# A change to a kernel

A Trainium2 kernel in Tile. Each change is traced through the code before it is run; then its result is given, and at the end why.

## The inputs

From the reference program:

~~~python
D_MODEL = 1024
BATCH = 1
SEQ = 256
DEPTH = 2
CHUNK = 64
HEAD_DIM = 128
MIX_WIDTH = D_MODEL
RET_WIDTH = MIX_WIDTH // 2
SB_WIDTH = MIX_WIDTH - RET_WIDTH
N_RET_HEADS = RET_WIDTH // HEAD_DIM
N_SB_HEADS = SB_WIDTH // HEAD_DIM
D_FF = ((8 * D_MODEL // 3 + 255) // 256) * 256
SB_BLOCK = 128
ROPE_BASE = 10000.0
EPS = 1e-6
IN_WIDTHS = (RET_WIDTH, RET_WIDTH, RET_WIDTH, RET_WIDTH, SB_WIDTH, SB_WIDTH, SB_WIDTH)
IN_WIDTH = sum(IN_WIDTHS)
IN_SPLITS = tuple(int(c) for c in np.cumsum(IN_WIDTHS)[:-1])
GRID_W = 64
CTX_LEN = 256
N_MOD = 9
D_FF_2 = int(math.ceil(8 * D_MODEL / 3 / 128)) * 128
FFN_RES = 0.5
NEG_INF = -1e30
A_WIDTH = D_MODEL // 4
A_HEADS = 4
A_HEAD_DIM = A_WIDTH // A_HEADS
CHUNK_2 = 128
B_WIDTH = D_MODEL // 2
B_HEADS = 4
B_V_DIM = B_WIDTH // B_HEADS
B_QK_DIM = B_V_DIM // 2
C_WIDTH = D_MODEL // 4
C_HEAD_DIM = 64
C_HEADS = C_WIDTH // C_HEAD_DIM
C_KV_HEADS = 2
C_GROUP = C_HEADS // C_KV_HEADS
WINDOW = 128
BLK = 128
W_UV_A = 2 * A_WIDTH
def setup_inputs(seed=0):
    out = dict(first_inputs(seed))
    for name, value in second_inputs(seed + 1).items():
        if name != "x":
            out[name + "_2"] = value
    return out
def setup_inputs(seed=0):
    import zlib
    import numpy as np
    out = dict(_drawn_inputs(seed))
    spreads = {}
    factors = {'ret_norm_g': 5.776,
     'sb_norm_g': 3.325,
     'norm2_g': 3.087,
     'final_g': 2.813,
     'norm_pre_2': 4.546,
     'norm_post_2': 5.186,
     'gmlp_v_gain_2': 25.357,
     'gmlp_b_s_2': 73.425,
     'diff_subln_2': 200.0,
     'swa_sink_2': 8.0}
    for name, (base, spread) in spreads.items():
        noise = np.random.default_rng([zlib.crc32(name.encode()), seed]).standard_normal(out[name].shape)
        drawn = base * np.exp(spread * noise) if base else spread * noise
        out[name] = __import__('jax').numpy.asarray(drawn.astype(out[name].dtype))
    for name, factor in factors.items():
        out[name] = (out[name] * factor).astype(out[name].dtype)
    return out
~~~

## The kernel

This version passes the check below. Parts that the changes do not touch are left out, as marked.

~~~python
import math
from contextlib import ExitStack
import numpy as np
import concourse.bass as bass
import concourse.tile as tile
from concourse import mybir
from concourse._compat import with_exitstack
F32 = mybir.dt.float32
F32R = mybir.dt.float32r
I32 = mybir.dt.int32
AF = mybir.ActivationFunctionType
ALU = mybir.AluOpType
AX = mybir.AxisListType
PSUM = bass.MemoryType.PSUM
P = 128
D = 1024
S = 256
KT = D // P
DEPTH = 2
DFF = 2816
NJ = DFF // P
EPS = 1e-6
NMOD = 9
IN1 = 3584
GC = 256
GW = 1024
R_SLOTS = 5
RAW_SLOTS = 3
LOOK = 12000.0
DIST = 2
# ... lines 31 to 37 stand in the diff
N_BASE = 256
C_COS1 = 0
C_SIN1 = 256
N_ROPE1 = 512
C_TRI = 0
C_VALID = 128
C_NEG = 256
C_ONED = 384
N_SB1 = 512
C_COS2 = 0
C_SIN2 = 256
C_ROT2 = 512
C_BAND = 640
N_C2 = 1152
N_DEC = 4 * 384
TABLES = (("base", N_BASE), ("rope1", N_ROPE1), ("sb1", N_SB1), ("c2", N_C2), ("dec", N_DEC))
def const_tables():
    f = np.float32
    t = {n: np.zeros((P, w), f) for n, w in TABLES}
    base, rope1, sb1, c2, dec = (t[n] for n, _ in TABLES)
# ... lines 58 to 75 left out
    ang2 = np.concatenate([ar, ar, ac, ac], axis=1).T
    c2[:, C_COS2:C_COS2 + S] = np.tile(np.cos(ang2), (2, 1))
    c2[:, C_SIN2:C_SIN2 + S] = np.tile(np.sin(ang2), (2, 1))
    for m in range(P):
        if (m // 16) % 2 == 0:
            c2[m + 16, C_ROT2 + m] = -1.0
        else:
            c2[m - 16, C_ROT2 + m] = 1.0
    k = np.arange(S)[None, :]
    for b in range(2):
        q = b * P + i[:, None]
        c2[:, C_BAND + b * S:C_BAND + (b + 1) * S] = np.where(np.abs(q - k) <= 128, 0.0, -1e30)
# ... lines 88 to 101 left out
class Unit:
    def __init__(self, pe, fn, grans, deps, stream):
        self.pe, self.fn, self.grans, self.deps, self.stream = pe, fn, grans, deps, stream
        self.start = self.end = None
class Stream(list):
    __hash__ = object.__hash__
    def __init__(self, name, prio):
        super().__init__()
        self.name, self.prio = name, prio
    def add(self, pe, fn, grans=(), deps=()):
        u = Unit(pe, fn, tuple(grans), tuple(deps), self)
        for g in u.grans:
            g.left += 1
        self.append(u)
        return u
def plan(streams, r_slots):
    pos = {s: 0 for s in streams}
    t = 0.0
    order, grans = [], []
# ... lines 121 to 124 left out
    while any(pos[s] < len(s) for s in streams):
        best = None
        for s in streams:
# ... lines 128 to 132 left out
            for d, lat in u.deps:
# ... lines 134 to 136 left out
                start = max(start, d.end + lat)
# ... lines 138 to 141 left out
            for g in u.grans:
                if g.idx is None:
                    j = len(grans) + n_new - r_slots
# ... lines 145 to 159 left out
        assert best is not None, [(s.name, pos[s], len(s)) for s in streams]
        _, s, u, start = best
        pos[s] += 1
        for g in u.grans:
            if g.idx is None:
                g.idx = len(grans)
# ... lines 166 to 169 left out
                gready.append(avail)
                gfree.append(None)
                g.start = start
                left[g.idx] = g.left
                grans.append(g)
# ... lines 175 to 177 left out
        for g in u.grans:
# ... lines 179 to 181 left out
        order.append(u)
    return order, grans
@with_exitstack
def tile_two_blocks(ctx: ExitStack, tc, io, out):
    nc = tc.nc
    V, A, PE, G = nc.vector, nc.scalar, nc.tensor, nc.gpsimd
    ctx.enter_context(tc.manual_schedule())
    cpool = ctx.enter_context(tc.tile_pool(name="cpool", bufs=1))
    raw_p = ctx.enter_context(tc.tile_pool(name="raw_p", bufs=RAW_SLOTS))
    hl_p = ctx.enter_context(tc.tile_pool(name="hl_p", bufs=R_SLOTS))
    wk = ctx.enter_context(tc.tile_pool(name="wk", bufs=1))
    sm = ctx.enter_context(tc.tile_pool(name="sm", bufs=4))
    ps_mm = ctx.enter_context(tc.tile_pool(name="ps_mm", bufs=8, space=PSUM))
    cst = cpool.tile([P, N_BASE], F32, name="cst")
    ident = cst[:, C_ID:C_ID + 128]
    onec = cst[:, C_ONE:C_ONE + 128]
    dr = ctx.enter_context(tc.tile_pool(name="dr", bufs=1, space=bass.MemoryType.DRAM))
    res = [wk.tile([P, 2, D], F32, name=f"res{c}") for c in range(2)]
    X, H = 0, 1
    vecs = cpool.tile([P, 320], F32, name="vecs")
    V_N1, V_N2, V_FIN, V_RET, V_SB, V_SUB = 0, 16, 32, 40, 48, 56
    V_C, V_PRE, V_POST, V_BM = 58, 74, 122, 170
    sc = cpool.tile([P, 2, KT], F32, name="sc")
    modt = [cpool.tile([P, 2, 72], F32, name=f"modt{l}") for l in range(DEPTH)]
# ... lines 206 to 215 left out
    def t2k(shape, name):
        return wk.tile(shape, F32, tag="t2k", name=name, bufs=4)
    def t1k(shape, name):
        return wk.tile(shape, F32, tag="t1k", name=name, bufs=4)
    def at_ps(shape, name):
        return ps_mm.tile(shape, F32, tag="mm", name=name)
    def mm_ps(shape, name):
        return ps_mm.tile(shape, F32, tag="mm", name=name)
# ... lines 224 to 229 left out
    def mm3(ps, lh, ll, rh, rl, first, last):
        PE.matmul(ps, lh, rh, start=first, stop=False)
        PE.matmul(ps, lh, rl, start=False, stop=False)
        PE.matmul(ps, ll, rh, start=False, stop=last)
# ... lines 234 to 243 left out
    def rsqrt_small(v):
# ... lines 245 to 248 left out
        V.tensor_single_scalar(y.bitcast(I32), v.bitcast(I32), 1, op=ALU.logical_shift_right)
# ... lines 250 to 252 left out
        for _ in range(3):
# ... lines 254 to 264 left out
        V.tensor_scalar(v, ps, inv, EPS, op0=ALU.mult, op1=ALU.add)
        return rsqrt_small(v)
    def bcast(rb, y):
        for j in range(y.shape[1]):
            PE.matmul(rb[:, j * P:(j + 1) * P], y[:, j:j + 1].to_broadcast([P, P]), ident,
                      start=True, stop=True)
    def sq_piece(c, b, e, src):
        if b == 0 and e == 0:
            ssq[c] = sm.tile([P, 2, 2], F32, tag=f"ssq{c}", name="ssq", bufs=2)
# ... lines 274 to 276 left out
    def rstd_tok(c):
        v = sm.tile([P, 16], F32, tag="rs_v", name="rs_v")[:, :2]
        V.tensor_add(v, ssq[c][:, :, 0], ssq[c][:, :, 1])
        V.tensor_scalar(v, v, 1.0 / D, EPS, op0=ALU.mult, op1=ALU.add)
        return rsqrt_small(v)
    def pre_units(st, c, gain_of, shift_of, deps):
        box = {}
        def head():
            r = rstd_tok(c)
            z = wk.tile([P, 2, D], F32, tag=f"A{c}", name=f"z{c}")
# ... lines 287 to 291 left out
        def tr(i):
            def fn():
                if i == 0:
                    ytile[c] = wk.tile([P, 2, KT, S], F32R, tag=f"y{c}", name=f"y{c}")
                y, z = ytile[c], box["z"]
                ps = mm_ps([P, 2, S], "mm_y")
                for j in range(2):
                    k = 2 * i + j
                    for b in range(2):
                        PE.transpose(ps[:, j, b * P:(b + 1) * P], z[:, b, k * P:(k + 1) * P], ident)
                for j in range(2):
                    k = 2 * i + j
                    if shift_of is None:
                        A.activation(y[:, 0, k, :], ps[:, j, :], AF.Copy, scale=gain_of(k))
                        V.scalar_tensor_tensor(y[:, 1, k, :], ps[:, j, :], gain_of(k), y[:, 0, k, :],
                                               op0=ALU.mult, op1=ALU.subtract)
                    else:
                        A.activation(y[:, 0, k, :], ps[:, j, :], AF.Identity, bias=shift_of(k), scale=gain_of(k))
                        t = t1k([P, S], "t")
                        V.scalar_tensor_tensor(t, ps[:, j, :], gain_of(k), y[:, 0, k, :],
                                               op0=ALU.mult, op1=ALU.subtract)
                        V.tensor_scalar_add(y[:, 1, k, :], t, shift_of(k))
            return fn
        d = [(u, 3000.0)]
        for i in range(4):
            u = st.add(4 * MM, tr(i), deps=d)
# ... lines 318 to 320 left out
        def fn():
            r = rstd_tok(c)
            for b in range(2):
                for e in range(2):
                    t = t2k([P, 512], "t2")
                    V.scalar_tensor_tensor(t, fo[c][b][e], r[:, b:b + 1], ctab[c][:, e * 512:(e + 1) * 512],
                                           op0=ALU.mult, op1=ALU.mult)
                    V.tensor_add(rpiece(c, b, e), rpiece(c, b, e), t)
                    sq_piece(c, b, e, rpiece(c, b, e))
        return st.add(0, fn, deps=deps)
    def coef_unit(st, l, c, j):
        def fn():
            ctab[c] = wk.tile([P, D], F32, tag=f"coef{c}", name=f"coef{c}")
            r = (2 * j + c) * 8
            G.dma_start(ctab[c], coefd[l][r:r + 8, :].rearrange("k p -> (k p)").unsqueeze(0).to_broadcast([P, D]))
        st.add(0, fn, deps=[(mod_done[l, j], 3000.0)])
    def row_units(st, c, gp, src_of, first, last, mode, deps):
        u = None
        order = ((0, 0), (0, 1), (1, 0), (1, 1)) if last else ((0, 0), (1, 0), (0, 1), (1, 1))
        for n_, (b, e) in enumerate(order):
            def fn(b=b, e=e, n_=n_):
                if first and n_ == 0:
                    if mode == "sb":
                        t = wk.tile([P, 2, D], F32, tag=f"A{c}", name=f"fo{c}")
                        fo[c] = [[t[:, x, y * 512:(y + 1) * 512] for y in range(2)] for x in range(2)]
                    else:
                        fo[c] = [[None, None], [None, None]]
                if mode == "sb":
                    ps = mm_ps([P, 512], "mm_r")
                else:
                    if first:
                        fo[c][b][e] = mm_ps([P, 512], "mm_f")
                    ps = fo[c][b][e]
                op, cl = (True, True) if mode == "sb" else (first, last)
                for k in range(2):
                    xh, xl = (t[:, b * P:(b + 1) * P] for t in src_of(k))
                    mm3(ps, xh, xl, wsl(gp[e], 0, k, 0, 512), wsl(gp[e], 1, k, 0, 512),
                        op and k == 0, cl and k == 1)
                if mode == "sb":
                    if first:
                        A.copy(fo[c][b][e], ps)
                    else:
                        V.tensor_add(fo[c][b][e], fo[c][b][e], ps)
                elif mode == "res" and last:
                    V.tensor_add(rpiece(c, b, e), rpiece(c, b, e), ps)
                if last:
                    sq_piece(c, b, e, rpiece(c, b, e) if mode == "res" else fo[c][b][e])
            u = st.add(6 * MM5, fn, grans=[gp[e]], deps=deps if n_ == 0 else ())
        return u
    def ffn(st, c, gg, gu, gd, mode, dep, pace):
        abox = {}
        cols = {}
        def col(j):
            def fn():
                y = ytile[c]
                ps = mm_ps([P, 2, S], "mm_c")
                proj(ps[:, 0, :], gg[j], y)
                proj(ps[:, 1, :], gu[j], y)
                sg = t1k([P, S], "sg")
                A.activation(sg, ps[:, 0, :], AF.Silu)
                a = t1k([P, S], "a")
                V.tensor_mul(a, sg, ps[:, 1, :])
                if j == 0:
                    abox["t"] = wk.tile([P, 4, 2, S], F32R, tag=f"B{c}", name=f"a{c}")
                hl = abox["t"][:, j % 4]
                A.copy(hl[:, 0, :], a)
                V.tensor_sub(hl[:, 1, :], a, hl[:, 0, :])
                abox[j] = hl
            cols[j] = st.add(48 * MM, fn, grans=[gg[j], gu[j]], deps=[dep] if j == 0 else ())
            pace.append(cols[j])
# ... lines 391 to 395 left out
                             [(cols[2 * s + 1], 2200.0)])
        for j in range(NJ):
            col(j)
            if j >= 2 and j % 2 == 0:
                row(j // 2 - 1)
        return row(NJ // 2 - 1)
    def load_m(ap, n):
        return [Gran(ap[:, i * P:(i + 1) * P].rearrange("(k p) n -> p k n", p=P), "m") for i in range(n)]
    def load_k(ap, n):
        return [[Gran(ap[512 * e:512 * (e + 1), i * GC:(i + 1) * GC].rearrange("(k p) n -> p k n", p=P), "k")
                 for e in range(2)] for i in range(n)]
    def load_rows(ap, n):
        return [[Gran(ap[i * GC:(i + 1) * GC, 512 * e:512 * (e + 1)].rearrange("(k p) n -> p k n", p=P), "row")
                 for e in range(2)] for i in range(n)]
    def load_mix(ap, n, kcols):
        return [load_k(ap[:, i * GC:(i + 1) * GC], 1)[0] if i in kcols else load_m(ap[:, i * GC:(i + 1) * GC], 2)
                for i in range(n)]
    sx = Stream("x", 2)
# ... lines 414 to 419 stand in the diff
    def start0():
        nc.sync.dma_start(cst, io["tab_base"])
        for b in range(2):
            nc.sync.dma_start(res[X][:, b, :], io["x"][0, b * P:(b + 1) * P, :])
        for n, tag in (("rope1", "kc"), ("sb1", "vc"), ("dec", "B1")):
            T1[n] = wk.tile([P, dict(TABLES)[n]], F32, tag=tag, name="tab_" + n)
            G.dma_start(T1[n], io["tab_" + n])
        rows = t2k([P, 4, P], "rows")
        r0, r1, r2, r3 = (rows[:, i, :] for i in range(4))
        def ld(r, at, src, n):
            G.dma_start(r[at:at + n, :], src)
        ld(r0, V_N1, io["norm1_g"].rearrange("l (k p) -> (l k) p", p=P), 16)
        ld(r0, V_N2, io["norm2_g"].rearrange("l (k p) -> (l k) p", p=P), 16)
        ld(r0, V_FIN, io["final_g"].rearrange("(k p) -> k p", p=P), 8)
        ld(r0, V_RET, io["ret_norm_g"].rearrange("l (k p) -> (l k) p", p=P), 8)
        ld(r0, V_SB, io["sb_norm_g"].rearrange("l (k p) -> (l k) p", p=P), 8)
        ld(r0, V_SUB, io["diff_subln_2"], 2)
        ld(r0, V_C, io["c_2"].rearrange("o (k p) -> (o k) p", p=P), 8)
# ... lines 438 to 440 left out
        ld(r2, 0, io["b_mod_2"][0].rearrange("(k p) -> k p", p=P), 72)
        ld(r3, 0, io["b_mod_2"][1].rearrange("(k p) -> k p", p=P), 72)
        lp = t2k([P, DEPTH, 4, 64], "lp")
        G.dma_start(lp.rearrange("p l i d -> p (l i d)"),
                    io["diff_lambda_2"].rearrange("l i d -> (l i d)").unsqueeze(0).to_broadcast([P, DEPTH * 256]))
        G.dma_start(sinkt.rearrange("p l h -> p (l h)"),
                    io["swa_sink_2"].rearrange("l h -> (l h)").unsqueeze(0).to_broadcast([P, DEPTH * 4]))
        tok["rows"] = [r0, r1, r2, r3]
        tok["lp"] = lp
        nc.sync.dma_start(res[H], io["ctx_2"][0].rearrange("(b p) d -> p b d", p=P))
    def start1():
        for b in range(2):
            for e in range(2):
                sq_piece(X, b, e, rpiece(X, b, e))
        rows = tok["rows"]
        ps = at_ps([P, 512], "at_v")
        n = [(0, 74), (74, 96), (170, 72), (242, 72)]
        for r, (at, m) in zip(rows, n):
            PE.transpose(ps[:, at:at + m], r[:m, :], ident[:m, :m])
        A.copy(vecs[:, :314], ps[:, :314])
    def start2():
        A.activation(sc.rearrange("p c k -> p (c k)"), vecs[:, V_C:V_C + 16], AF.Silu)
# ... lines 463 to 465 left out
        sl = sm.tile([P, DEPTH, 2], F32, tag="sl", name="sl", bufs=1)
        V.tensor_reduce(sl, pr, axis=AX.X, op=ALU.add)
        el = sm.tile([P, DEPTH, 2], F32, tag="el", name="el", bufs=1)
        A.activation(el, sl, AF.Exp)
        for l in range(DEPTH):
# ... lines 471 to 473 left out
            V.tensor_scalar_mul(subg[:, l:l + 1], vecs[:, V_SUB + l:V_SUB + l + 1], 1.0 - li)
    sx.add(0, start0)
    u_s1 = sx.add(4 * MM, start1)
    u_s2 = sx.add(0, start2)
    mod_done = {}
    totals = {}
    def mod_units(l, lo, hi, pace, after, buffers):
        wm = io["w_mod_2"][l]
        M = {}
        g0, g1 = 8 * lo, 8 * hi
        def load(g):
            if g < g1:
                i, k = divmod(g, 8)
                G.dma_start(M["raw"][g % len(M["raw"])], wm[k * P:(k + 1) * P, i * D:(i + 1) * D])
        def part(g):
            i, k = divmod(g, 8)
            def fn():
                if g == g0:
                    M["raw"], M["acc"] = buffers()
                    for n in range(len(M["raw"])):
                        load(g + n)
# ... lines 495 to 517 stand in the diff
                cf = sm.tile([P, 2, KT], F32, tag="cf", name="cf", bufs=1)
                pre = vecs[:, V_PRE + (l * 3 + j) * 8:V_PRE + (l * 3 + j) * 8 + 8]
                post = vecs[:, V_POST + (l * 3 + j) * 8:V_POST + (l * 3 + j) * 8 + 8]
                i1, i2 = (3 * j + 1) * 8, (3 * j + 2) * 8
                for c in range(2):
                    V.scalar_tensor_tensor(gain[l][c][:, j, :], modt[l][:, c, i1:i1 + 8], 1.0, pre,
                                           op0=ALU.add, op1=ALU.mult)
                    V.scalar_tensor_tensor(cf[:, c, :], modt[l][:, c, i2:i2 + 8],
                                           0.5 if j != 1 else 1.0, post, op0=ALU.mult, op1=ALU.mult)
                ps = st_ps("st_c")
                PE.transpose(ps[0:16, :P], cf.rearrange("p c k -> p (c k)"), ident)
                t = t1k([P, S], "cft")
                A.copy(t[0:16, :P], ps[0:16, :P])
                G.dma_start(coefd[l][16 * j:16 * j + 16, :], t[0:16, :P])
            return fn
# ... lines 533 to 545 stand in the diff
        return lambda k: modt[l][:, c, 24 * j + k:24 * j + k + 1]
    def split_o(c, k, n, src):
        o = otile[c]
        A.copy(o[:, 0, k:k + n, :], src)
        V.tensor_sub(o[:, 1, k:k + n, :], src, o[:, 0, k:k + n, :])
    def block1_layer(l, dep):
        gw = load_mix(io["w_in"][l], IN1 // GC, (4, 5, 12, 13))
        B = {}
        def alloc1():
            kq = wk.tile([P, 2, 4, S], F32, tag="k2", name="kq")
            vg = wk.tile([P, 2, 4 * S], F32, tag="v2", name="vg1")
            skq = wk.tile([P, 2, 4, S], F32, tag="A0", name="skq")
            svo = wk.tile([P, 2, 4 * S], F32, tag="A1", name="svo")
            B["rk"], B["rq"], B["sk"], B["sq"] = kq[:, 0], kq[:, 1], skq[:, 0], skq[:, 1]
            B["rv"] = vg[:, 0].rearrange("p (b n) -> p b n", b=2)
            B["rg"] = vg[:, 1].rearrange("p (h n) -> p h n", h=4)
            B["sv"] = svo[:, 0].rearrange("p (b n) -> p b n", b=2)
            B["ro"] = B["so"] = svo[:, 1].rearrange("p (h n) -> p h n", h=4)
        u = pre_units(sx, X, lambda k: vecs[:, V_N1 + 8 * l + k:V_N1 + 8 * l + k + 1], None, dep)
        first = [(u, 2500.0)]
        ev = {}
        def rope(name, gi):
            def fn():
                ps = mm_ps([P, 2, S], "mm_c")
                for m in range(2):
                    proj(ps[:, m, :], gw[gi][m], ytile[X])
                hb = gi % 2
                if gi == 2:
                    alloc1()
                dst = B[name][:, 2 * hb:2 * hb + 2, :]
                t2 = t2k([P, 2, S], "rt")
                cos = T1["rope1"][:, C_COS1:C_COS1 + S].unsqueeze(1).to_broadcast([P, 2, S])
                V.tensor_mul(dst, ps, cos)
                for a, b in ((0, 64), (64, 0)):
                    sn = T1["rope1"][b:b + 64, C_SIN1:C_SIN1 + S].unsqueeze(1).to_broadcast([64, 2, S])
                    V.tensor_mul(t2[a:a + 64], ps[b:b + 64], sn)
                V.tensor_add(dst, dst, t2)
            return fn
        def plain(name, gi, scale):
            def fn():
                ps = mm_ps([P, 2, S], "mm_c")
                for m in range(2):
                    proj(ps[:, m, :], gw[gi][m], ytile[X])
                hb = gi % 2
                dst = B[name][:, 2 * hb:2 * hb + 2, :]
                if name == "rg":
                    A.activation(dst, ps, AF.Silu)
                elif scale != 1.0:
                    A.mul(dst, ps, scale)
                else:
                    A.copy(dst, ps)
            return fn
        def tokm(name, gi):
            def fn():
                ps = mm_ps([P, 2, GC], "mm_c")
                proj_t(ps, gw[gi], ytile[X])
                hb = gi % 2
                A.copy(B[name][:, :, hb * GC:(hb + 1) * GC], ps)
            return fn
        order = [(rope("rk", 2), 2, "rk0"), (rope("rq", 0), 0, "rq0"), (tokm("rv", 4), 4, "rv0"),
# ... lines 606 to 610 left out
        for fn, gi, nm in order:
            ev[nm] = sx.add(48 * MM, fn, grans=gw[gi], deps=first)
            first = ()
        def av(ps, v, h, w):
            PE.matmul(ps[:, :S], v[:, 0, h * P:(h + 1) * P], w[:, 0:S], start=True, stop=False)
            PE.matmul(ps[:, P:S], v[:, 1, h * P:(h + 1) * P], w[:, S:S + P], start=False, stop=True)
        def scores(ps, k, q, h):
            PE.matmul(ps[:, 0:S], k[:, h, 0:P], q[:, h, :], start=True, stop=True)
            PE.matmul(ps[:, S:S + P], k[:, h, P:S], q[:, h, P:S], start=True, stop=True)
        ret = []
        for h in range(4):
# ... lines 622 to 627 left out
            u1 = sat.add(1.5 * MM4, r1, deps=[(ev[f"rk{h // 2}"], 4000.0), (ev[f"rq{h // 2}"], 4000.0)])
            def r2(h=h):
                if h == 0:
                    B["rq2"] = wk.tile([P, 4, S], F32, tag="wt", name="rq2", bufs=2)
# ... lines 632 to 634 left out
            u2 = sat.add(1.5 * MM4, r2, deps=[(u1, 1200.0), (ev[f"rv{h // 2}"], 1000.0)])
            def r3(h=h):
                ps = at_ps([P, 512], "at_m")
                PE.matmul(ps[:, :S], T1["sb1"][:, C_ONED:C_ONED + P], B["ro"][:, h, :], start=True, stop=True)
                V.tensor_sub(B["ro"][:, h, :], B["ro"][:, h, :], ps[:, :S])
                A.activation(B["rq2"][:, h, :], B["ro"][:, h, :], AF.Square)
            ret.append(sat.add(MM4, r3, deps=[(u2, 1000.0)]))
        def head_stats(src, name):
            def f():
                ps = st_ps("st_h")
                for h in range(4):
                    for b in range(2):
                        PE.matmul(ps[:, 2 * h + b:2 * h + b + 1], B[src][:, h, b * P:(b + 1) * P], onec[:, 0:1],
# ... lines 648 to 651 left out
        for h in range(4):
            def s1(h=h):
                ps = at_ps([P, 512], "at_z")
                scores(ps, B["sk"], B["sq"], h)
                if h % 2 == 0:
                    B["zz"] = wk.tile([P, 2, 384], F32, tag="p", name="z", bufs=3)
# ... lines 658 to 669 left out
            u1 = sat.add(1.5 * MM4, s1, deps=[(ev[f"sk{h // 2}"], 1500.0), (ev[f"sq{h // 2}"], 1500.0)])
            def s2(h=h):
# ... lines 672 to 674 left out
                PE.matmul(ps[:, 0:S], tri, sp[:, 0:S], start=True, stop=False)
                PE.matmul(ps[:, P:S], onec, sp[:, S:S + P], start=False, stop=True)
                PE.matmul(ps[:, S:S + P], tri, sp[:, S:S + P], start=True, stop=True)
                V.tensor_sub(z, z, ps[:, :384])
                A.activation(z, z, AF.Exp)
            u2 = sat.add(2 * MM4, s2, deps=[(u1, 4500.0)])
            def s3(h=h):
                if h == 0:
                    B["sq2"] = wk.tile([P, 4, S], F32, tag="wt", name="sq2", bufs=2)
# ... lines 684 to 687 left out
            sbu.append((u1, u2, h, s3))
        def rapply():
            otile[X] = wk.tile([P, 2, KT, S], F32R, tag="y0", name="o0")
            for hb in range(2):
# ... lines 692 to 694 left out
                for j in range(2):
                    h = 2 * hb + j
                    V.scalar_tensor_tensor(t[:, j, :], B["ro"][:, h, :],
                                           vecs[:, V_RET + 4 * l + h:V_RET + 4 * l + h + 1],
                                           rb[:, j * S:(j + 1) * S], op0=ALU.mult, op1=ALU.mult)
                V.tensor_mul(t, t, B["rg"][:, 2 * hb:2 * hb + 2, :])
                split_o(X, 2 * hb, 2, t)
        def sapply():
            for hb in range(2):
# ... lines 704 to 706 left out
                for j in range(2):
                    h = 2 * hb + j
                    V.scalar_tensor_tensor(t[:, j, :], B["so"][:, h, :],
                                           vecs[:, V_SB + 4 * l + h:V_SB + 4 * l + h + 1],
                                           rb[:, j * S:(j + 1) * S], op0=ALU.mult, op1=ALU.mult)
                split_o(X, 4 + 2 * hb, 2, t)
        ur = sat.add(8 * MM4 / 2, head_stats("rq2", "rrs"), deps=[(ret[-1], 1200.0)])
        ura = sat.add(8 * MM4 / 2, rapply, deps=[(ur, 1800.0), (ev["rg1"], 1500.0)])
        u3 = None
        for u1, u2, h, s3 in sbu:
            u3 = sat.add(1.5 * MM4, s3, deps=[(u2, 1200.0), (ev[f"sv{h // 2}"], 1000.0)])
        us = sat.add(8 * MM4 / 2, head_stats("sq2", "srs"), deps=[(u3, 1500.0)])
        usa = sat.add(8 * MM4 / 2, sapply, deps=[(us, 1800.0)])
        go = load_rows(io["w_out"][l], 4)
        for i in range(4):
            dep = [(ura, 2500.0)] if i == 0 else ([(usa, 2500.0)] if i == 2 else ())
            def src(k, i=i):
                o = otile[X]
                return o[:, 0, 2 * i + k, :], o[:, 1, 2 * i + k, :]
            u = row_units(sx, X, go[i], src, i == 0, i == 3, "res", dep)
        u = pre_units(sx, X, lambda k: vecs[:, V_N2 + 8 * l + k:V_N2 + 8 * l + k + 1], None, [(u, 1000.0)])
        if l == DEPTH - 1:
            def fg():
                ctab[X] = wk.tile([P, D], F32, tag="coef0", name="fing")
                G.dma_start(ctab[X], io["final_g"].unsqueeze(0).to_broadcast([P, D]))
            sx.add(0, fg)
        u = ffn(sx, X, load_m(io["w_gate"][l], NJ), load_m(io["w_up"][l], NJ),
                load_rows(io["w_down"][l], 11), "res", (u, 1500.0), pace0)
        return [(u, 1000.0)], usa
    dep = [(u_s1, 0.0)]
    for l in range(DEPTH):
        dep, usa1 = block1_layer(l, dep)
    def fin_norm():
        r = rstd_tok(X)
        for b in range(2):
            for e in range(2):
                V.scalar_tensor_tensor(rpiece(X, b, e), rpiece(X, b, e), r[:, b:b + 1],
                                       ctab[X][:, e * 512:(e + 1) * 512], op0=ALU.mult, op1=ALU.mult)
# ... lines 745 to 758 stand in the diff
    C2 = {}
    def open2():
        for b in range(2):
            for e in range(2):
                sq_piece(H, b, e, rpiece(H, b, e))
        C2["t"] = wk.tile([P, N_C2], F32, tag="c2", name="tab_c2")
        G.dma_start(C2["t"], io["tab_c2"])
    u_open = sh.add(0, open2, deps=[(usa1, 0.0), (mod_done[0, 0], 1000.0)])
    ORDER = [5, 6, 7, 8, 9, 2, 3, 4, 1, 0]
    def attn2(l, c, main, gw, kv_only, dep, kvdeps):
        B = {}
        nk = 4 if c == X else 2
        n = nk * P
        n0 = nk - 2
        half = slice(S, 2 * S) if c == X else slice(0, S)
        ev = {}
        late = []
        def flush():
            while late:
                late.pop(0)()
        def colps(gi):
            ps = mm_ps([P, 2, S], "mm_c")
            for m in range(2):
                proj(ps[:, m, :], gw[gi][m], ytile[c])
            return ps
        def rope2(dst, src, m):
            ps = at_ps([P, 2, S], "at_r")
            for j in range(m):
                PE.matmul(ps[:, j, :], C2["t"][:, C_ROT2:C_ROT2 + P], src[:, j, :], start=True, stop=True)
            cos = C2["t"][:, C_COS2:C_COS2 + S].unsqueeze(1).to_broadcast([P, m, S])
            sin = C2["t"][:, C_SIN2:C_SIN2 + S].unsqueeze(1).to_broadcast([P, m, S])
# ... lines 790 to 793 left out
        def step(name, fn, g, deps=(), after=None):
            u = main.add(48 * MM, fn, grans=g, deps=deps)
# ... lines 796 to 799 left out
            if after is not None:
                late.append(lambda: ev.__setitem__(name, main.add(2 * MM4, after, deps=[(u, 1000.0)])))
        def alloc():
            at = wk.tile([P, KT, S], F32, tag=f"A{c}", name=f"at{c}")
            bt = wk.tile([P, KT, S], F32, tag=f"B{c}", name=f"bt{c}")
            B["q"], B["qc"], B["cos"] = at[:, 0:4], at[:, 4:6], at[:, 6:8]
            B["bo"], B["gv"], B["gu"] = bt[:, 0:4], bt[:, 4:6], bt[:, 6:8]
            if c == H:
                K2["k"] = wk.tile([P, 4, 512], F32, tag="k2", name="k2")
                K2["v"] = wk.tile([P, 4, 512], F32, tag="v2", name="v2")
                K2["kc"] = wk.tile([P, 512], F32, tag="kc", name="kc")
                K2["vc"] = wk.tile([P, 4, P], F32, tag="vc", name="vc")
        def roped(name, gi, dst_of, scale, nop, deps=()):
            box = {}
            def fn():
                if name == "kb0":
                    alloc()
                ps = colps(gi)
                t = dst_of() if c == H else t2k([P, 2, S], "kr")
                if scale == 1.0:
                    A.copy(t, ps)
                else:
                    A.mul(t, ps, scale)
                box["t"] = t
            def after():
                rope2(dst_of(), box["t"], 2)
            step(name, fn, gw[gi], deps, after if c == X else None)
        def vb(i):
            def fn():
                ps = mm_ps([P, 2, GC], "mm_c")
                proj_t(ps, gw[7 + i], ytile[c])
                A.copy(K2["v"][:, n0:n0 + 2, i * GC:(i + 1) * GC], ps)
            step(f"vb{i}", fn, gw[7 + i])
        def kcvc():
            box = {}
            def fn():
                ps = colps(9)
                t = t2k([P, 2, S], "kcr")
                A.copy(t, ps)
                box["t"] = t
            def after():
                t = box["t"]
                ps = at_ps([P, 512], "at_t")
                for b in range(2):
                    PE.transpose(ps[:, b * P:(b + 1) * P], t[:, 1, b * P:(b + 1) * P], ident)
                A.copy(K2["vc"][:, n0:n0 + 2, :].rearrange("p b n -> p (b n)"), ps[:, :S])
                if c == X:
                    rope2(K2["kc"][:, half].unsqueeze(1), t[:, 0:1, :], 1)
# ... lines 848 to 850 left out
        def uvv():
            def fn():
                ps = mm_ps([P, 2, GC], "mm_c")
                proj_t(ps, gw[1], ytile[c])
                vf = B["gv"]
                A.activation(vf, ps, AF.Gelu_apprx_tanh)
                v = vf.rearrange("p b n -> p (b n)").rearrange("p (a d) -> p a d", d=64)
                q = t2k([P, 8, 64], "t2")
                V.tensor_mul(q, v, v)
                ss = sm.tile([P, 8], F32, tag="gss", name="gss", bufs=2)
                V.tensor_reduce(ss, q, axis=AX.X, op=ALU.add)
                r = rstd_from(ss, 8, 1.0 / 64)
                V.tensor_mul(v, v, r.unsqueeze(2).to_broadcast([P, 8, 64]))
                V.tensor_mul(vf, vf, K2["vg"].unsqueeze(1).to_broadcast([P, 2, GC]))
            step("v", fn, gw[1])
        def uvu():
            def fn():
                A.activation(B["gu"], colps(0), AF.Gelu_apprx_tanh)
            step("u", fn, gw[0])
        roped("kb0", 5, lambda: K2["k"][:, 0:2, half], 1.0, 1, [dep] + ([(totals[l, 8], 0.0)] if c == H else []))
# ... lines 871 to 877 left out
        if c == H or l == DEPTH - 1:
            def layer_consts():
                ws = t2k([P, 4, P], "wsr")
                nc.sync.dma_start(ws, io["gmlp_w_s_2"][l].rearrange("h p q -> p h q"))
                vb_ = wk.tile([P, 512], F32, tag="vgbs", name="vgbs")
                K2["vg"] = vb_[:, :GC]
                K2["bs"] = vb_[:, GC:].rearrange("p (i n) -> p i n", i=2)
                G.dma_start(K2["vg"], io["gmlp_v_gain_2"][l].rearrange("h d -> (h d)").unsqueeze(0).to_broadcast([P, GC]))
                for h in range(4):
                    G.dma_start(K2["bs"][(h % 2) * 64:(h % 2) * 64 + 64, h // 2, :],
                                io["gmlp_b_s_2"][l, h].unsqueeze(0).to_broadcast([64, P]))
                K2["wsr"] = ws
            u = main.add(0, layer_consts)
            def wst():
                ps = at_ps([P, 4, P], "at_w")
                for h in range(4):
                    PE.transpose(ps[:, h, :], K2["wsr"][:, h, :], ident)
                K2["ws"] = wk.tile([P, 4, P], F32, tag="ws", name="ws")
                A.copy(K2["ws"], ps)
            late.append(lambda: main.add(4 * MM, wst))
# ... lines 898 to 903 left out
        def ptile():
            return wk.tile([P, 2, 512], F32, tag="p", name="p", bufs=3)
        def soft(p, ps, extra=None):
            m = sm.tile([P, 1], F32, tag="m", name="m", bufs=8)
            V.tensor_reduce(m, ps[:, :n], axis=AX.X, op=ALU.max, negate=True)
            if extra is not None:
                V.scalar_tensor_tensor(m, extra, -1.0, m, op0=ALU.mult, op1=ALU.min)
            s = sm.tile([P, 1], F32, tag="s", name="s", bufs=8)
            A.activation(p[:, :n], ps[:, :n], AF.Exp, bias=m, accum_out=s)
            if extra is not None:
                e = sm.tile([P, 1], F32, tag="e", name="e", bufs=8)
# ... lines 915 to 917 left out
        def recip(se):
# ... lines 919 to 921 left out
            r = sm.tile([P, 1], F32, tag="r", name="r", bufs=8)
            V.reciprocal(r, s)
            return r
        def transpose_w(w, wt, b):
            ps = at_ps([P, 4, P], "at_t")
            for j in range(nk):
                PE.transpose(ps[:, j, :], w[:, j * P:(j + 1) * P], ident)
            A.copy(wt[:, :nk, b * P:(b + 1) * P], ps[:, :nk, :])
        items = []
        for h in range(4):
            for b in range(2):
                def sc(h=h, b=b):
                    pt = ptile()
                    for m in range(2):
                        ps = at_ps([P, 512], "at_s")
                        PE.matmul(ps[:, :n], B["q"][m * 64:m * 64 + 64, h, b * P:(b + 1) * P],
# ... lines 938 to 946 left out
                def trp(h=h, b=b):
                    if b == 0:
                        B["wt", h] = wk.tile([P, 4, S], F32, tag="wt", name="wt", bufs=2)
                    transpose_w(B["w"].pop(0), B["wt", h], b)
                def avf(h=h):
                    ps = at_ps([P, 512], "at_o")
                    for j in range(nk):
                        PE.matmul(ps[:, :S], K2["v"][:, j, h * P:(h + 1) * P], B["wt", h][:, j, :],
# ... lines 955 to 958 left out
                def bst(h=h):
                    if h == 0:
                        B["brv"] = sm.tile([P, 8], F32, tag=f"brv{c}", name="brv", bufs=1)
                    ps = st_ps("st_h")
                    for e in range(2):
                        PE.matmul(ps[:, e:e + 1], B["bq"][:, e * P:(e + 1) * P], onec[:, 0:1], start=True, stop=True)
                    V.tensor_scalar(B["brv"][:, 2 * h:2 * h + 2], ps[:, 0:2], 1.0 / P, EPS, op0=ALU.mult, op1=ALU.add)
                d = [(ev[f"kb{h // 2}"], 3000.0), (ev[f"qb{h // 2}"], 3000.0)]
                items.append((2 * MM4 * n / 256, sc, d, (tr, trp),
                              (avf, [(ev["vb0"], 1000.0), (ev["vb1"], 1000.0)], bst) if b == 1 else None))
        for v in range(2):
            for g in range(2):
                for b in range(2):
                    hh = v * 2 + g
                    def sc(v=v, g=g, b=b, hh=hh):
                        ps = at_ps([P, 512], "at_s")
                        PE.matmul(ps[:, :n], B["qc"][v * 64:v * 64 + 64, g, b * P:(b + 1) * P],
                                  K2["kc"][v * 64:v * 64 + 64, 0:n], start=True, stop=True)
                        if c == X:
# ... lines 978 to 983 left out
                    def trp(hh=hh, b=b):
                        if b == 0:
                            B["wtc", hh] = wk.tile([P, 4, S], F32, tag="wt", name="wtc", bufs=2)
                        transpose_w(B["w"].pop(0), B["wtc", hh], b)
                    def avc(v=v, g=g, hh=hh):
                        ps = at_ps([P, 512], "at_c")
                        sl = slice(g * 64, g * 64 + 64)
                        for j in range(nk):
                            PE.matmul(ps[sl, :S], K2["vc"][:, j, v * 64:v * 64 + 64],
# ... lines 993 to 995 left out
                    items.append((MM4 * n / 256, sc, d, (tr, trp), (avc, [], None) if b == 1 else None))
        scu = []
        extra = list(kvdeps)
        def add_sc(i):
            scu.append(sat.add(items[i][0], items[i][1], deps=items[i][2] + extra))
# ... lines 1001 to 1005 left out
        for i in range(len(items)):
            tv = sat.add(0, items[i][3][0], deps=[(scu[i], 1500.0)])
            if i + DIST < len(items):
                add_sc(i + DIST)
            tu = sat.add(nk * MM, items[i][3][1], deps=[(tv, 1500.0)])
# ... lines 1011 to 1013 left out
            if items[i][4]:
                av, ad, bst = items[i][4]
                def go_av(av=av, ad=ad, bst=bst, tu=tu):
                    u = sat.add(nk * MM4, av, deps=[(tu, 1200.0)] + ad)
                    if bst is not None:
                        post.append(lambda: sat.add(MM4, bst, deps=[(u, 1000.0)]))
                    return u
                post.append(go_av)
# ... lines 1022 to 1025 left out
        def gm():
            ps = at_ps([P, 2, 2, P], "at_g")
            for b in range(2):
                for h in range(4):
                    PE.matmul(ps[(h % 2) * 64:(h % 2) * 64 + 64, h // 2, b, :], B["gv"][:, b, h * 64:h * 64 + 64],
                              K2["ws"][:, h, :], start=True, stop=True)
            t = t2k([P, 2, 2, P], "t2")
            for i in range(2):
                V.tensor_add(t[:, i], ps[:, i], K2["bs"][:, i, :].unsqueeze(1).to_broadcast([P, 2, P]))
            tf = t.rearrange("p i b n -> p i (b n)")
            V.tensor_mul(tf, tf, B["gu"])
            otile[c] = wk.tile([P, 2, KT, S], F32R, tag=f"y{c}", name=f"o{c}")
# ... lines 1038 to 1040 left out
        ug = sat.add(8 * MM4 / 2, gm, deps=[(ev["v"], 5000.0), (ev["u"], 1500.0), (last, 800.0)])
# ... lines 1042 to 1049 left out
        uba = sat.add(8 * MM4 / 2, bapply, deps=[(ug, 3500.0)])
        return {0: (ug, 2500.0), 3: (ug, 3500.0), 1: (uba, 2500.0), 2: (uba, 2500.0)}, ev
    cur = {X: [(u_fin, 4500.0)], H: [(u_open, 3000.0)] + [(u, 0.0) for u, _ in dep]}
    pace = {}
    for l in range(DEPTH):
# ... lines 1055 to 1064 left out
        for c, main in ((H, sh), (X, sx)):
            mode = "sb" if c == H else XMODE
            u = pre_units(main, c, mgain(l, c, 0), mshift(l, c, 0), cur[c] + [(mod_done[l, 0], 1500.0)])
# ... lines 1068 to 1072 left out
            u = pre_units(main, c, mgain(l, c, 1), mshift(l, c, 1), [(u, 5500.0), (mod_done[l, 1], 1500.0)])
# ... lines 1074 to 1078 left out
                hev = ev
                if last:
                    continue
            for n_, i in enumerate((0, 3, 1, 2)):
                def src(k, i=i, c=c):
                    o = otile[c]
                    return o[:, 0, 2 * i + k, :], o[:, 1, 2 * i + k, :]
                u = row_units(main, c, go[i], src, n_ == 0, n_ == 3, mode, [od[i]])
            att_end[l, c] = od[1][0]
            u = post_units(main, c, [(u, 1000.0)])
            u = pre_units(main, c, mgain(l, c, 2), mshift(l, c, 2), [(u, 5500.0), (mod_done[l, 2], 1500.0)])
            coef_unit(main, l, c, 2)
            u = ffn(main, c, *f1, "ps" if last else mode, (u, 1500.0), pace.setdefault((l, c, 1), []))
            u = post_units(main, c, [(u, 1000.0)])
            cur[c] = [(u, 5500.0)]
        if l == 0:
            mod_units(1, 0, 4, pace[0, H, 1][1:21], [(att_end[0, X], 0.0)], mod_buf2)
    def finish():
# ... lines 1097 to 1103 stand in the diff
    PW = GW // NP
    def emit_dma():
        while st["dma"] < len(grans) and st["dma"] - RAW_SLOTS < st["piece"] // NP:
            g = grans[st["dma"]]
            r = raw_p.tile([P, GW], F32, tag="raw", name="raw")
            rv = r.rearrange("p (k n) -> p k n", k={"m": 8, "k": 4, "row": 2}[g.kind])
            if isinstance(g.ap, list):
                for e, ap in enumerate(g.ap):
                    nc.sync.dma_start(rv[:, :, 64 * e:64 * e + 64], ap)
            else:
                nc.sync.dma_start(rv, g.ap)
            raws[st["dma"]] = r
            st["dma"] += 1
    def emit_piece():
        i, p = divmod(st["piece"], NP)
        g = grans[i]
        if p == 0:
            g.hl = hl_p.tile([P, 2, GW], F32R, tag="hl", name="hl")
# ... lines 1122 to 1129 left out
    used = {g.idx: g.left for g in grans}
    first = True
    for u in order:
        need = max([g.idx for g in u.grans], default=-1)
        while not first and st["piece"] < NP * len(grans):
            i, p = divmod(st["piece"], NP)
            if i >= R_SLOTS and used[i - R_SLOTS] > 0:
                assert i > need
                break
            if i > need and u.start < grans[i].start - LOOK + p * 700.0:
# ... lines 1140 to 1142 left out
        for g in u.grans:
# ... lines 1144 to 1151 left out
def kernel(**inputs):
# ... lines 1153 to 1164 left out
    out = nc.dram_tensor("out_0_dram", (1, S, D), F32, kind="ExternalOutput").ap()
# ... lines 1166 to 1169 left out
~~~

## The check

Each version is built for the chip and then run in the instruction-level simulator with its race detector on. The run must end, and the outputs must be finite and agree with the reference within bounds. A version can fail by a data race, a semaphore race, a deadlock, NaN or inf, wrong values, a read of memory that it has not written, or a refusal by the build. The simulator fills memory that was never written with NaN and refuses most reads of bytes that still belong to an earlier tile. Tile gives a tile its slot at its first write; tiles of one tag take their slots in the order in which the code first writes them, while other ready work may be reordered; a deadlock over slots is found when the kernel is built. The race detector takes semaphore waits and drains, with what follows from them, as order. Queue order serves between TensorE's matmuls and transposes, except in the row-tile case below; on another engine it does not order a compute instruction's write after an earlier compute instruction's read, whatever the distance. It also counts as data races, when nothing orders them, two engines on one PSUM bank and 32-partition quadrant, reads included; two matmuls from different row tiles of one tiling mode into one bank and quadrant; and two Pool instructions in which different Q7 cores both read or both write the same 16 partitions, the cores being counted from each operand's start partition. A wait on an engine's compute instruction covers its earlier compute instructions. Most reads of SBUF or PSUM bytes last written under another tensor's name are refused, padding included.

## Change 1, to the kernel above

~~~diff
--- before.py
+++ after.py
@@ -31,7 +31,7 @@
 MM = 112.0
 MM5 = 215.0
 XMODE = "ps"
-MOD_LAT = (9000.0, 1000.0)
+MOD_LAT = (9000.0, 5000.0)
 MM4 = 432.0
 C_ID = 0
 C_ONE = 128
@@ -414,6 +414,7 @@
     sh = Stream("h", 0)
     sat = Stream("att", 1)
     smod = Stream("mod", -1)
+    stot = Stream("tot", -2)
     tok = {}
     T1 = {}
     pace0, pace1 = [], []
@@ -495,23 +496,21 @@
                 r = M["raw"][g % len(M["raw"])]
                 for c in range(2):
                     if k == 0:
-                        V.tensor_scalar_mul(M["acc"][c], r, sc[:, c, k:k + 1])
+                        V.tensor_scalar_mul(M["acc"][i % 2][c], r, sc[:, c, k:k + 1])
                     else:
-                        V.scalar_tensor_tensor(M["acc"][c], r, sc[:, c, k:k + 1], M["acc"][c],
+                        V.scalar_tensor_tensor(M["acc"][i % 2][c], r, sc[:, c, k:k + 1], M["acc"][i % 2][c],
                                                op0=ALU.mult, op1=ALU.add)
                 load(g + len(M["raw"]))
             return fn
-        def total(i):
-            def fn():
-                for c in range(2):
-                    for e in range(2):
-                        ps = mm_ps([P, 4, P], "mm_t")
-                        for j in range(4):
-                            PE.transpose(ps[:, j, :], M["acc"][c][:, (4 * e + j) * P:(4 * e + j + 1) * P], ident)
-                        V.tensor_reduce(modt[l][:, c, 8 * i + 4 * e:8 * i + 4 * e + 4], ps, axis=AX.X, op=ALU.add)
-                bm = vecs[:, V_BM + 72 * l + 8 * i:V_BM + 72 * l + 8 * i + 8]
-                V.tensor_add(modt[l][:, :, 8 * i:8 * i + 8], modt[l][:, :, 8 * i:8 * i + 8],
-                             bm.unsqueeze(1).to_broadcast([P, 2, 8]))
+        def total(i, c, e):
+            def fn():
+                ps = mm_ps([P, 4, P], "mm_t")
+                m = modt[l][:, c, 8 * i + 4 * e:8 * i + 4 * e + 4]
+                for j in range(4):
+                    PE.transpose(ps[:, j, :], M["acc"][i % 2][c][:, (4 * e + j) * P:(4 * e + j + 1) * P], ident)
+                V.tensor_reduce(m, ps, axis=AX.X, op=ALU.add)
+                at = V_BM + 72 * l + 8 * i + 4 * e
+                V.tensor_add(m, m, vecs[:, at:at + 4])
             return fn
         def fin(j):
             def fn():
@@ -533,13 +532,18 @@
         for g in range(g0, g1):
             dep = [(pace[(g - g0) * len(pace) // (g1 - g0)], 0.0)] + after
             i, k = divmod(g, 8)
-            if k == 0 and g > g0:
-                dep.append((totals[l, i - 1], MOD_LAT[1]))
+            if k == 0 and i >= lo + 2:
+                dep.append((totals[l, i - 2], 1000.0))
             u = smod.add(0, part(g), deps=dep)
             if k == 7:
-                u = totals[l, i] = smod.add(16 * MM, total(i), deps=[(u, MOD_LAT[0])])
+                lat = MOD_LAT[0]
+                for c in range(2):
+                    for e in range(2):
+                        u = stot.add(4 * MM, total(i, c, e), deps=[(u, lat)])
+                        lat = MOD_LAT[1]
+                totals[l, i] = u
                 if i % 3 == 2:
-                    mod_done[l, i // 3] = smod.add(MM, fin(i // 3), deps=[(u, 7000.0)])
+                    mod_done[l, i // 3] = stot.add(MM, fin(i // 3), deps=[(u, MOD_LAT[0])])
     def mgain(l, c, j):
         return lambda k: gain[l][c][:, j, k:k + 1]
     def mshift(l, c, j):
@@ -745,14 +749,15 @@
                 sq_piece(X, b, e, rpiece(X, b, e))
     u_fin = sx.add(0, fin_norm, deps=dep)
     def mod_buf1():
-        t = wk.tile([P, 4, D], F32, tag="y1", name="modbuf")
-        r = wk.tile([P, D], F32, tag="coef1", name="modraw")
-        return [t[:, 0, :], t[:, 1, :], r], [t[:, 2, :], t[:, 3, :]]
+        a = wk.tile([P, 2, 2, D], F32, tag="y1", name="modacc")
+        r = [wk.tile([P, D], F32, tag="coef1", name="modraw"), wk.tile([P, N_C2], F32, tag="c2", name="modraw")]
+        return [t[:, 0:D] for t in r], [[a[:, x, 0, :], a[:, x, 1, :]] for x in range(2)]
     def mod_buf2():
-        r = [wk.tile([P, D], F32, tag="wt", name="modraw", bufs=2) for _ in range(2)]
-        t = wk.tile([P, 2, D], F32, tag="k2", name="modr2")
+        r = wk.tile([P, 2, D], F32, tag="k2", name="modraw")
+        r2 = [wk.tile([P, D], F32, tag="p", name="modraw", bufs=3) for _ in range(2)]
         a = wk.tile([P, 2, D], F32, tag="v2", name="modacc")
-        return r + [t[:, 0, :], t[:, 1, :]], [a[:, 0, :], a[:, 1, :]]
+        a2 = [wk.tile([P, D], F32, tag="wt", name="modacc", bufs=2) for _ in range(2)]
+        return [r[:, 0, :], r[:, 1, :]] + r2, [[a[:, 0, :], a[:, 1, :]], a2]
     mod_units(0, 0, 4, pace0[1:19] + pace0[23:41], [(u_s2, 0.0)], mod_buf1)
     K2 = {}
     att_first, att_end = {}, {}
@@ -1097,7 +1102,7 @@
         for b in range(2):
             nc.sync.dma_start(out[0, b * P:(b + 1) * P, :], res[X][:, b, :])
     sx.add(0, finish, deps=cur[X])
-    order, grans = plan([sx, sat, sh, smod], R_SLOTS)
+    order, grans = plan([sx, sat, sh, smod, stot], R_SLOTS)
     st = {"dma": 0, "piece": 0}
     raws = {}
     NP = 2
~~~

### Trace

1. The diff, hunk by hunk.
- `MOD_LAT` goes from (9000, 1000) to (9000, 5000). These are planner latencies only.
- A new `Stream("tot", -2)` is added and passed to `plan`.
- `part` now accumulates into `M["acc"][i % 2][c]`.
- `total(i)` becomes four units `total(i, c, e)`, each with one PSUM tile, four transposes, one reduce and one bias add of 4 columns.
- The accumulator wait becomes `totals[l, i - 2]` for `i >= lo + 2`. Totals and `fin` move to `stot`.
- `mod_buf1` makes tag `y1` (4 x 1024 F32) all accumulators. The raws are `coef1` and, newly, tag `c2` (1152 F32).
- `mod_buf2` takes raws from `k2` (2 x 1024) and two `p` tiles, with accumulators in `v2` and two `wt` tiles.

2. Arithmetic of the totals. Do the split units cover the same columns? `m` spans `8*i + 4*e` to +4 for each c, and the bias starts at `72*l + 8*i + 4*e`, so both c get the same bias, as the old broadcast gave. The PSUM tile [P,4,128] is 2 KiB, one bank. `V.tensor_reduce` sums 128 columns per j into `m` before the add. The values are unchanged.

3. Accumulator parity. In the first call lo=0, so i=0 uses acc[0], i=1 acc[1], and i=2 returns to acc[0]. Could part (2, k=0) overwrite before total(0) has read? Its dep `totals[l, 0]` puts it after all four totals of i=0, because the totals chain and `totals[l, i] = u` holds the last. Tile then adds the WAR wait from program order. With i=3, acc[1] waits for totals[0,1]. For a call starting at lo=4, i=6 waits for 4, and i=5 uses the other buffer. This closes.

4. Raws of two slots. At g==g0 the code loads g and g+1, and afterwards part(g) issues `load(g + 2)` into the slot it has just read. `load` returns for `g >= g1`. Even g uses `coef1`, odd g uses `c2`. Only `t[:, 0:D]` of the 1152-wide tile is written and only that is read, so no unwritten byte is touched there.

5. Shapes and space. `y1` as a `y` tile is [P,2,8,256], 4096 words, and the new accumulator is 2*2*1024 = 4096 words. `c2` has 1152 words in both uses. `p` is 2*512 = 1024, `wt` 4*256 = 1024, `k2` and `v2` 2048. No slot grows. The `p` and `wt` users state bufs 3 and 2, matching.

6. `mod_buf2` lifetimes. H attention's `alloc` writes `k2` and `v2` in `kb0`, whose dep is `(totals[l, 8], 0.0)`. Score units write `p` after `kb0`, and `wt` later. So the raws and accumulators of modulation up to i=8 are finished in emission order. For the call on layer 1 the start is gated on `att_end[0, X]`. The call between is in left-out lines and is not judged.

7. Tag `c2`, the new sharer. Who else owns it? `open2` does: `C2["t"] = wk.tile([P, N_C2], F32, tag="c2", ...)` followed by `G.dma_start(C2["t"], ...)`. No `bufs` is given there, so the pool's `bufs=1` applies. Is `open2` emitted after the last use of the `c2` raw, which is part(31)? Its deps are `usa1` and `(mod_done[0, 0], 1000.0)`. `mod_done[0, 0]` is `fin(0)` after i=2, that is after part(23). The call runs to g=31, so parts 24 to 31 are not covered by that dep.

8. Times. The pace list is 36 long, for 32 parts: entries 0..17 are pace0[1..18], and 18..35 are pace0[23..40]. Each layer has 22 columns.
- g=23: 23*36//32 = 25, pace0[30], layer 1 column 8.
- g=29: 32, pace0[37], column 15.
- g=31: 34, pace0[39], column 17.

From column 8's end, the totals of i=2 take 9000 + 448 + 3*(5000 + 448) = 25792. `fin` adds 9000 + 112, giving 34904, and `open2` is eligible at 35904. Columns 9 to 17 cost 9*5376 = 48384 of PE time alone, and the row units between (4*1290 = 5160 per pair of columns) push column 17 beyond 65000. Even column 15 is at 37632 without any rows. `usa1` of layer 1 precedes that layer's FFN. So the plan would emit `open2` before part(29) and part(31). Lines of the picker are left out, but no printed dep holds `open2` back.

9. Consequence. In emission order the Pool queue receives the table DMA to `C2["t"]`, then, in part(29), `load(31)` into the old `c2` raw. `C2["t"]` needs the single slot, which is freed only when every accessor of the raw is done, including `load(31)` and the reads in part(31). `load(31)` stands behind the table DMA on the same engine under `tc.manual_schedule()`. That is a cycle: the table waits for the raw's release, and the release waits for a DMA queued behind the table. It could be broken only if the builder moved the later load ahead of the blocked DMA.

10. Did the old code have this? The old raws of `mod_buf1` were in `y1` and `coef1`, and `c2` belonged to `open2` alone, so an early `open2` was harmless.

11. Do `y1` and `coef1` still close? H's `pre_units` waits on `cur[H]`, which includes the last unit of `dep`, the end of layer 1's FFN. From column 17 that is at least 4*5376 + 3*5160 = 36984, while the last total of i=3 starts at about 25344. These two tags are emitted in a safe order.

12. Weighing. Arithmetic, parity, sizes and the other tags hold. The one fault is the `c2` raw outliving the point where `open2` claims its only slot, a slot cycle that would be met at build, before any value is computed. The residual doubt is the left-out picker and any reordering of the blocked DMA. The forecast is a deadlock over slots.

Verdict before the run: it deadlocks (chance of passing: 17 in 100).

### Result

The version deadlocked.

~~~text
DeadlockException: Deadlock detected!
Tile tab_c2_6373 (needed by I-6374, InstDMACopy from kernel.py::770) is waiting for a slot of tag 'c2' of pool 'wk' (bufs=1); all of that tag's slots are held by modraw_1783.
Tile raw_6689 (needed by I-6690, InstDMACopy from kernel.py::1119) is waiting for a slot of tag 'raw' (without tag= or offset=, a tile's tag is its name) of pool 'raw_p' (bufs=3); all of that tag's slots are held by raw_6555, raw_6617, raw_6624.
If the tiles on a line above must be live at the same time, raise bufs= for their tag or give some of them another tag.
  line 1171, in kernel: with _tile.TileContext(nc) as tc:
~~~

## Trying a fix

Steps 7 to 9 found it: `tab_c2_6373`, written by I-6374 in `open2`, waits for the one `c2` slot of pool `wk`, held by `modraw_1783`. The second line, `raw_6689` waiting on three held `raw` slots, likely follows from it. `open2` has to wait for `totals[0, 3]`.

~~~diff
--- before.py
+++ after.py
@@ -535,4 +535,6 @@
             if k == 0 and i >= lo + 2:
                 dep.append((totals[l, i - 2], 1000.0))
+            elif g == g0 and (l, lo - 1) in totals:
+                dep.append((totals[l, lo - 1], 1000.0))
             u = smod.add(0, part(g), deps=dep)
             if k == 7:
@@ -769,5 +771,5 @@
         C2["t"] = wk.tile([P, N_C2], F32, tag="c2", name="tab_c2")
         G.dma_start(C2["t"], io["tab_c2"])
-    u_open = sh.add(0, open2, deps=[(usa1, 0.0), (mod_done[0, 0], 1000.0)])
+    u_open = sh.add(0, open2, deps=[(usa1, 0.0), (mod_done[0, 0], 1000.0), (totals[0, 3], 0.0)])
     ORDER = [5, 6, 7, 8, 9, 2, 3, 4, 1, 0]
     def attn2(l, c, main, gw, kv_only, dep, kvdeps):
~~~

`totals[0, 3]` follows `part(31)`, so the table comes after every access to the `c2` raw, and H's first `y1` write after the last total. The second edit restores, where a call follows another of its layer, the order that moving totals to `stot` lost. Neither edge depends on H's first layer, so no planning cycle shows. No slot grows. Left-out calls and later `p` or `wt` lifetimes could still hide a second deadlock. Chance of passing: 80 in 100.

The patched version passed the check.

The pass confirms that `(totals[0, 3], 0.0)` cures the fault; the patched version was not run on a chip. It gives up any start of `open2` before that total. "`open2` has to wait for `totals[0, 3]`" is stricter than the fault: for `c2` an order after `part(31)`, which holds the raw's last read, is enough. The `elif` was not tested alone, and its need is a guess at left-out `mod_units` calls. "Neither edge depends on H's first layer" is false: `totals[1, 3]` rests on `pace[0, H, 1][1:21]`, columns of H's layer 0 FFN.

## Why change 1 failed

The deciding rule comes from the message: a new tile waits while all slots of its tag are held. A slot returns only after the old tile's accesses, so under `tc.manual_schedule()`, with one slot in the tag, an access that stands in an engine's queue behind the new tile's first write, as `load(31)` stands behind the table DMA, closes a cycle. Putting the last of those accesses before that write in the code avoids it.

In the kernel before the change, only `open2` used `c2` in the printed lines; the raws lay in `y1` and `coef1`, and those of `mod_buf2` in `wt` and `k2`, so no modulation part could hold its slot.

On a chip. The build stops while the instructions are being ordered, so no program exists and nothing reaches a chip.

The trace in hindsight. Step 7 decided it, by finding that the deps of `open2` cover parts up to 23 while the raw lives to part 31; step 8 gave the times and step 9 the cycle. Steps 7, 8 and 9 hold. Step 6 is loose in one place: `alloc` only calls `wk.tile`, so for H `K2["k"]` is first written by the copy in `kb0` and `K2["v"]` in the `vb` units. Step 3 closes the reuse of accumulators within one call only; between calls that share buffers it rests on left-out lines.

Step 8 rested on the left-out picker, step 9 on the builder not moving the load ahead, and step 6 left the unprinted `mod_units` call unjudged. The message settles steps 8 and 9: the holder is a `modraw` in `c2`, and no reordering freed it. The pass of the patched version shows no further failure in that check.

To carry over. When a change puts a scratch buffer into a single-slot tag that another unit already claims, check that the claiming unit's deps, or its place in its stream, put it after the scratch buffer's last load and last read, not just after an earlier milestone of the same work.
